# Start-up of the retention layer: loading of the first three token tiles and head-0 weights, and the order of stages in the first trips of the unit loop

A Trainium2 kernel in Tile, reviewed for correctness before it was run.

## The reference

~~~python
import math
import jax, jax.numpy as jnp
from jax import lax
import numpy as np
D_MODEL = 1024
BATCH = 1
SEQ = 1024
DEPTH = 2
CHUNK = 64
N_A_LAYERS = DEPTH // 2
N_B_LAYERS = DEPTH - N_A_LAYERS
RET_HEADS = 8
RET_QK_DIM = D_MODEL // RET_HEADS
RET_V_DIM = 2 * RET_QK_DIM
RET_QK_WIDTH = RET_HEADS * RET_QK_DIM
RET_WIDTH = RET_HEADS * RET_V_DIM
RET_IN_WIDTH = 2 * RET_QK_WIDTH + 2 * RET_WIDTH
DIFF_HEADS = 8
DIFF_HEAD_DIM = D_MODEL // (2 * DIFF_HEADS)
DIFF_V_DIM = 2 * DIFF_HEAD_DIM
DIFF_QK_WIDTH = DIFF_HEADS * 2 * DIFF_HEAD_DIM
DIFF_WIDTH = DIFF_HEADS * DIFF_V_DIM
DIFF_IN_WIDTH = DIFF_QK_WIDTH + DIFF_WIDTH
KV_WIDTH = DIFF_QK_WIDTH + DIFF_WIDTH
ROPE_THETA = 10000.0
Q_BLOCK = 128
EPS = 1e-6
kernel_name = "yoco_retention_diffattn_sandwich"
def rmsnorm(x, g):
    xf = x.astype(jnp.float32)
    y = xf * lax.rsqrt(jnp.mean(xf * xf, axis=-1, keepdims=True) + EPS)
    return (y * g.astype(jnp.float32)).astype(x.dtype)
def rope(x):
    s, dim = x.shape[1], x.shape[-1]
    half = dim // 2
    inv = ROPE_THETA ** (-jnp.arange(half, dtype=jnp.float32) / half)
    ang = jnp.arange(s, dtype=jnp.float32)[:, None] * inv[None, :]
    shape = (1, s) + (1,) * (x.ndim - 3) + (half,)
    cos = jnp.cos(ang).reshape(shape)
    sin = jnp.sin(ang).reshape(shape)
    xf = x.astype(jnp.float32)
    x1, x2 = xf[..., :half], xf[..., half:]
    return jnp.concatenate([x1 * cos - x2 * sin, x1 * sin + x2 * cos], axis=-1).astype(x.dtype)
def retention(q, k, v):
    b, s, h, dk = q.shape
    dv = v.shape[-1]
    n = s // CHUNK
    log_gamma = jnp.log1p(-jnp.exp2(-5.0 - jnp.arange(h, dtype=jnp.float32)))
    pos = jnp.arange(CHUNK, dtype=jnp.float32)
    diff = pos[:, None] - pos[None, :]
    decay_mask = jnp.where(diff[None] >= 0,
                           jnp.exp(jnp.maximum(diff, 0.0)[None] * log_gamma[:, None, None]),
                           0.0)
    q_decay = jnp.exp((pos[None, :] + 1.0) * log_gamma[:, None])[:, :, None]
    k_decay = jnp.exp((CHUNK - 1.0 - pos[None, :]) * log_gamma[:, None])[:, :, None]
    chunk_decay = jnp.exp(CHUNK * log_gamma)[None, :, None, None]
    def to_chunks(t):
        return t.astype(jnp.float32).reshape(b, n, CHUNK, h, t.shape[-1]).transpose(1, 0, 3, 2, 4)
    qc = to_chunks(q)
    kc = to_chunks(k) * (dk ** -0.5)
    vc = to_chunks(v)
    scores = jnp.einsum('nbhid,nbhjd->nbhij', qc, kc) * decay_mask[None, None]
    intra = jnp.einsum('nbhij,nbhje->nbhie', scores, vc)
    def step(state, inp):
        q_i, k_i, v_i = inp
        inter = jnp.einsum('bhcd,bhde->bhce', q_i * q_decay, state)
        state = state * chunk_decay + jnp.einsum('bhcd,bhce->bhde', k_i * k_decay, v_i)
        return state, inter
    state0 = jnp.zeros((b, h, dk, dv), jnp.float32)
    _, inter = lax.scan(step, state0, (qc, kc, vc))
    o = (intra + inter).transpose(1, 0, 3, 2, 4).reshape(b, s, h, dv)
    mu = jnp.mean(o, axis=-1, keepdims=True)
    var = jnp.mean(jnp.square(o - mu), axis=-1, keepdims=True)
    return (o - mu) * lax.rsqrt(var + EPS)
def diff_attention(q, k, v, lam):
    b, s, h, _, dh = q.shape
    dv = v.shape[-1]
    nblk = s // Q_BLOCK
    scale = dh ** -0.5
    qb = q.reshape(b, nblk, Q_BLOCK, h, 2, dh).transpose(1, 0, 2, 3, 4, 5)
    kf = k.astype(jnp.float32)
    vf = v.astype(jnp.float32)
    key_chunk = jnp.arange(s) // CHUNK
    neg = jnp.finfo(jnp.float32).min
    def block(args):
        q_i, i = args
        q_chunk = (i * Q_BLOCK + jnp.arange(Q_BLOCK)) // CHUNK
        mask = key_chunk[None, :] <= q_chunk[:, None]
        sc = jnp.einsum('bqhtd,bkhtd->bhtqk', q_i.astype(jnp.float32), kf) * scale
        p = jax.nn.softmax(jnp.where(mask, sc, neg), axis=-1)
        w = p[:, :, 0] - lam * p[:, :, 1]
        return jnp.einsum('bhqk,bkhe->bqhe', w, vf)
    out = lax.map(block, (qb, jnp.arange(nblk)))
    return out.transpose(1, 0, 2, 3, 4).reshape(b, s, h, dv)
def setup_inputs(seed: int = 0) -> dict:
    key = jax.random.key(seed)
    ks = jax.random.split(key, 16)
    f32 = jnp.float32
    def nrm(k, shape, scale):
        return jax.random.normal(k, shape, f32) * scale
    return {
        "x": nrm(ks[0], (BATCH, SEQ, D_MODEL), 1.0),
        "pre_norm": 1.0 + nrm(ks[1], (DEPTH, D_MODEL), 0.02),
        "post_norm": 1.0 + nrm(ks[2], (DEPTH, D_MODEL), 0.02),
        "w_in_a": nrm(ks[3], (N_A_LAYERS, D_MODEL, RET_IN_WIDTH), D_MODEL ** -0.5),
        "w_out_a": nrm(ks[4], (N_A_LAYERS, RET_WIDTH, D_MODEL), RET_WIDTH ** -0.5),
        "kv_norm": 1.0 + nrm(ks[5], (D_MODEL,), 0.02),
        "w_kv": nrm(ks[6], (D_MODEL, KV_WIDTH), D_MODEL ** -0.5),
        "w_in_b": nrm(ks[7], (N_B_LAYERS, D_MODEL, DIFF_IN_WIDTH), D_MODEL ** -0.5),
        "lam_q1": nrm(ks[8], (N_B_LAYERS, DIFF_HEAD_DIM), 0.1),
        "lam_k1": nrm(ks[9], (N_B_LAYERS, DIFF_HEAD_DIM), 0.1),
        "lam_q2": nrm(ks[10], (N_B_LAYERS, DIFF_HEAD_DIM), 0.1),
        "lam_k2": nrm(ks[11], (N_B_LAYERS, DIFF_HEAD_DIM), 0.1),
        "sub_norm_b": 1.0 + nrm(ks[12], (N_B_LAYERS, DIFF_V_DIM), 0.02),
        "w_out_b": nrm(ks[13], (N_B_LAYERS, DIFF_WIDTH, D_MODEL), DIFF_WIDTH ** -0.5),
    }
def reference(x, pre_norm, post_norm, w_in_a, w_out_a, kv_norm, w_kv, w_in_b,
              lam_q1, lam_k1, lam_q2, lam_k2, sub_norm_b, w_out_b):
    b, s, _ = x.shape
    k_shared = None
    v_shared = None
    for layer in range(DEPTH):
        h = rmsnorm(x, pre_norm[layer])
        if layer < N_A_LAYERS:
            proj = h @ w_in_a[layer]
            q = proj[..., :RET_QK_WIDTH].reshape(b, s, RET_HEADS, RET_QK_DIM)
            k = proj[..., RET_QK_WIDTH:2 * RET_QK_WIDTH].reshape(b, s, RET_HEADS, RET_QK_DIM)
            v = proj[..., 2 * RET_QK_WIDTH:2 * RET_QK_WIDTH + RET_WIDTH].reshape(b, s, RET_HEADS, RET_V_DIM)
            gate = proj[..., 2 * RET_QK_WIDTH + RET_WIDTH:]
            o = retention(rope(q), rope(k), v).reshape(b, s, RET_WIDTH)
            y = (o.astype(x.dtype) * jax.nn.silu(gate)) @ w_out_a[layer]
        else:
            j = layer - N_A_LAYERS
            if k_shared is None:
                kv = rmsnorm(x, kv_norm) @ w_kv
                k_shared = rope(kv[..., :DIFF_QK_WIDTH].reshape(b, s, DIFF_HEADS, 2, DIFF_HEAD_DIM))
                v_shared = kv[..., DIFF_QK_WIDTH:].reshape(b, s, DIFF_HEADS, DIFF_V_DIM)
            lambda_init = 0.8 - 0.6 * math.exp(-0.3 * layer)
            lam = (jnp.exp(jnp.sum(lam_q1[j].astype(jnp.float32) * lam_k1[j].astype(jnp.float32)))
                   - jnp.exp(jnp.sum(lam_q2[j].astype(jnp.float32) * lam_k2[j].astype(jnp.float32)))
                   + lambda_init)
            proj = h @ w_in_b[layer - N_A_LAYERS]
            q = rope(proj[..., :DIFF_QK_WIDTH].reshape(b, s, DIFF_HEADS, 2, DIFF_HEAD_DIM))
            gate = proj[..., DIFF_QK_WIDTH:]
            o = diff_attention(q, k_shared, v_shared, lam)
            o = rmsnorm(o, sub_norm_b[j]) * (1.0 - lambda_init)
            o = o.reshape(b, s, DIFF_WIDTH).astype(x.dtype)
            y = (o * jax.nn.silu(gate)) @ w_out_b[j]
        x = x + rmsnorm(y, post_norm[layer])
    return x
_drawn_inputs = setup_inputs
def setup_inputs(seed=0):
    import zlib
    import numpy as np
    out = dict(_drawn_inputs(seed))
    spreads = {}
    factors = {'kv_norm': 3.019, 'lam_k1': 8.0, 'lam_q2': 8.0, 'sub_norm_b': 5.363}
    for name, (base, spread) in spreads.items():
        noise = np.random.default_rng([zlib.crc32(name.encode()), seed]).standard_normal(out[name].shape)
        drawn = base * np.exp(spread * noise) if base else spread * noise
        out[name] = __import__('jax').numpy.asarray(drawn.astype(out[name].dtype))
    for name, factor in factors.items():
        out[name] = (out[name] * factor).astype(out[name].dtype)
    return out
~~~

## The kernel before

This version passed the check below.

~~~python
import math
from contextlib import ExitStack
from itertools import islice
import numpy as np
import concourse.bass as bass
import concourse.tile as tile
from concourse import mybir
from concourse._compat import with_exitstack
from concourse.masks import make_identity
F32 = mybir.dt.float32
F32R = mybir.dt.float32r
AF = mybir.ActivationFunctionType
ALU = mybir.AluOpType
AX = mybir.AxisListType
P = 128
D = 1024
S = 1024
NC = S // P
NS = D // P
H = 8
DV = 256
EPS = 1e-6
LAM_INIT = 0.8 - 0.6 * math.exp(-0.3 * 1)
NEG = -3.0e38
def f32(ap):
    return ap.bitcast(F32)
@with_exitstack
def yoco_kernel(ctx: ExitStack, tc: tile.TileContext, a: dict):
    nc = tc.nc
    const = ctx.enter_context(tc.tile_pool(name="const", bufs=1))
    sb = ctx.enter_context(tc.tile_pool(name="sb", bufs=1))
    dram = ctx.enter_context(tc.tile_pool(name="dram", bufs=1, space=bass.MemoryType.DRAM))
    psum = ctx.enter_context(tc.tile_pool(name="psum", bufs=1, space=bass.MemoryType.PSUM))
    ogd = dram.tile([S, 2 * D], F32, name="ogd")
    y0d = dram.tile([S, D], F32, name="y0d")
    x2d = dram.tile([S, D], F32, name="x2d")
    og2d = dram.tile([S, D], F32, name="og2d")
    gd = dram.tile([S, D], F32, name="gd")
    uid = iter(range(1 << 30))
    BUFS = {"x": 4, "w": 12, "wa": 4, "st": 4, "k": 6, "v": 3, "m": 48, "u": 3}
    def sbuf(tag, shape, dt, nm):
        return sb.tile(shape, dt, name=f"{nm}_{next(uid)}", tag=tag, bufs=BUFS[tag])
    def xt(shape, nm, dt=F32R):
        return sbuf("x", shape, dt, nm)
    def wt(shape, nm, dt=F32R):
        return sbuf("w", shape, dt, nm)
    def wta(shape, nm, dt=F32R):
        return sbuf("wa", shape, dt, nm)
    def st_(shape, nm):
        return sbuf("st", shape, F32, nm)
    def kt(shape, nm, dt=F32):
        return sbuf("k", shape, dt, nm)
    def sm(n):
        return sbuf("m", [P, n], F32, "m")
    PB = {"g": 2, "s2": 2, "s": 2}
    def ps(tag, n=512):
        return psum.tile([P, n], F32, name=f"p{tag}_{next(uid)}", tag=tag, bufs=PB[tag])
    gains = const.tile([P, 25], F32, name="gains")
    g_pre0, g_pre1, g_kv, g_sub = gains[:, 0:8], gains[:, 8:16], gains[:, 16:24], gains[:, 24:25]
    ident = const.tile([P, P], F32, name="ident")
    mhalf = const.tile([P, 4], F32, name="mhalf")
    rstd = const.tile([P, NC], F32, name="rstd")
    def split(hi, lo, src, scale=None):
        if scale is None:
            nc.scalar.activation(hi, src, AF.Copy)
            nc.vector.tensor_tensor(out=lo, in0=src, in1=f32(hi), op=ALU.subtract)
        else:
            nc.scalar.activation(hi, src, AF.Copy, scale=scale)
            nc.vector.scalar_tensor_tensor(
                out=lo, in0=src, scalar=scale, in1=f32(hi), op0=ALU.mult, op1=ALU.subtract
            )
    def mm3(out, ops, first=True, last=True):
        n = 3 * len(ops)
        i = 0
        for lh, ll, rh, rl in ops:
            for l, r in ((lh, rh), (lh, rl), (ll, rh)):
                nc.tensor.matmul(out, l, r, start=(first and i == 0), stop=(last and i == n - 1))
                i += 1
    def rsqrt(out, in_, mul, add, n=1):
        t = sm(n)
        nc.vector.tensor_scalar(out=t, in0=in_, scalar1=mul, scalar2=add, op0=ALU.mult, op1=ALU.add)
        nc.gpsimd.tensor_tensor(out=out, in0=t, in1=mhalf[:, 0:n], op=ALU.pow)
    tabA = const.tile([P, 2 * S], F32, name="tabA", tag="tab")
    cosA = tabA[:, 0 : NC * 64].rearrange("p (c d) -> p c d", c=NC)
    ssinA = tabA[:, NC * 64 : NC * 192].rearrange("p (c e d) -> p c e d", c=NC, e=2)
    mask = tabA[:, 1536:1664]
    avec, svec, s2vec = (tabA[:, o : o + NC * H].rearrange("p (c h) -> p c h", c=NC) for o in (1664, 1728, 1792))
    dvs = tabA[:, 1856 : 1856 + 2 * H].rearrange("p (a h) -> p a h", a=2)
    xT = [[xt([P, NS, 512], f"xT{th}{hl}") for hl in range(2)] for th in range(2)]
    def load_x(c, parts=1):
        th, o = c // 4, (c % 4) * P
        n = NS // parts
        st = st_([P, NS, P], "stx")
        for i in range(parts):
            sl = slice(i * n, (i + 1) * n)
            nc.sync.dma_start(st[:, sl], a["xT"][c, :, sl])
            split(xT[th][0][:, sl, o : o + P], xT[th][1][:, sl, o : o + P], st[:, sl])
    def stats_x(c):
        xr = st_([P, D], "xr")
        nc.sync.dma_start(xr, a["x"][c * P : (c + 1) * P, :])
        junk = kt([P, D], "junk")
        ssq = sm(1)
        nc.scalar.activation(junk, xr, AF.Square, accum_out=ssq)
        r = rstd[:, c : c + 1]
        rsqrt(r, ssq, 1.0 / D, EPS)
        nc.vector.tensor_scalar(out=avec[:, c, :], in0=dvs[:, 0, :], scalar1=r, scalar2=r, op0=ALU.mult, op1=ALU.mult)
        nc.vector.tensor_scalar(out=svec[:, c, :], in0=dvs[:, 1, :], scalar1=r, scalar2=None, op0=ALU.mult)
        nc.vector.tensor_tensor(out=s2vec[:, c, :], in0=svec[:, c, :], in1=svec[:, c, :], op=ALU.mult)
    def load_qkv(h, s, tiles):
        w = wt([P, 2, 512], f"wq{h}{s}")
        tiles.append(w)
        st = st_([P, 512], "stw")
        nc.sync.dma_start(st, a["wa"][h, s, :, 0:512])
        split(w[:, 0, :], w[:, 1, :], st, g_pre0[:, s : s + 1])
    def load_gate(h, s, tiles):
        if s % 4 == 0:
            w = wta([P, 4, 2, 256], f"wg{h}{s}")
            tiles += [w[:, i] for i in range(4)]
        st = st_([P, 2, 256], "stg")
        nc.sync.dma_start(st, a["wa"][h, s : s + 2, :, 512:768].rearrange("s p c -> p s c"))
        for i in range(2):
            split(tiles[s + i][:, 0], tiles[s + i][:, 1], st[:, i], g_pre0[:, s + i : s + i + 1])
    def load_wa(h):
        wq, wg = [], []
        for s in range(NS):
            load_qkv(h, s, wq)
            if s % 2 == 1:
                load_gate(h, s - 1, wg)
        return wq, wg
    nc.sync.dma_start(gains, a["gains"])
    load_x(0, parts=2)
    wq, wg = [], []
    load_qkv(0, 0, wq)
    load_qkv(0, 1, wq)
    load_x(1)
    for s in range(2, NS):
        load_qkv(0, s, wq)
    make_identity(nc, ident)
    nc.vector.memset(mhalf, -0.5)
    nc.sync.dma_start(dvs, a["dvs"])
    nc.sync.dma_start(cosA, a["cosA"])
    nc.sync.dma_start(ssinA, a["ssinA"])
    stats_x(0)
    for s in range(0, NS, 2):
        load_gate(0, s, wg)
    nc.sync.dma_start(mask, a["mask"])
    load_x(2)
    stats_x(1)
    w_next = (wq, wg)
    def xs(c, s):
        th, o = c // 4, (c % 4) * P
        return xT[th][0][:, s, o : o + P], xT[th][1][:, s, o : o + P]
    def gemm_qkv(pqs, wq, slabs):
        for s in slabs:
            for c, pq in pqs:
                mm3(pq, [(*xs(c, s), wq[s][:, 0, :], wq[s][:, 1, :])], s == 0, s == NS - 1)
    def rotate(u):
        c = u["c"]
        pq, pp, wg = u["pq"], u["pp"], u["wg"]
        a1 = kt([P, 1024], "a1")
        r1, r2 = kt([P, 1024], "r1", F32R), kt([P, 768], "r2", F32R)
        t1, t2, qk, og = (a1[:, i * 256 : i * 256 + 256] for i in range(4))
        u.update(qk=qk, qkT=t1, sc=t2[:, 0:P], og=og)
        u["v"] = r1[:, 0:512].rearrange("p (a d) -> p a d", a=2)
        u["us"] = r1[:, 512:1024].rearrange("p (a d) -> p a d", a=2)
        u["kk"], u["qq"], u["ss"] = (r2[:, i * 256 : i * 256 + 256].rearrange("p (a d) -> p a d", a=2) for i in range(3))
        q4 = pq[:, 0:256].rearrange("p (f e d) -> p f e d", f=2, e=2)
        o4 = lambda t: t.rearrange("p (e f d) -> p f e d", e=2, f=2)
        cb = cosA[:, c, :].unsqueeze(1).unsqueeze(1).to_broadcast([P, 2, 2, 64])
        snb = ssinA[:, c].unsqueeze(2).to_broadcast([P, 2, 2, 64])
        nc.vector.tensor_tensor(out=o4(t1), in0=q4, in1=cb, op=ALU.mult)
        nc.vector.tensor_tensor(out=o4(t2), in0=q4[:, ::-1], in1=snb, op=ALU.mult)
        nc.gpsimd.tensor_tensor(out=qk, in0=t1, in1=t2, op=ALU.add)
        split(u["v"][:, 0, :], u["v"][:, 1, :], pq[:, 256:512], avec[:, c, u["h"] : u["h"] + 1])
    def gate_and_transpose(u):
        c, qk, qkT = u["c"], u["qk"], u["qkT"]
        pgt = u["pp"][:, 0:256]
        mm3(pgt, [(*xs(c, s), u["wg"][s][:, 0, :], u["wg"][s][:, 1, :]) for s in range(NS)])
        pt = ps("s", 256)
        nc.tensor.transpose(pt[:, 0:P], qk[:, 0:P], ident)
        nc.tensor.transpose(pt[:, P:256], qk[:, P:256], ident)
        nc.scalar.activation(qkT, pt, AF.Copy)
        nc.scalar.activation(u["og"], pgt, AF.Silu, scale=rstd[:, c : c + 1])
        if c < NC - 1:
            kk = u["kk"]
            nc.scalar.activation(kk[:, 0, :], qk[:, P:256], AF.Copy)
            nc.gpsimd.tensor_tensor(out=kk[:, 1, :], in0=qk[:, P:256], in1=f32(kk[:, 0, :]), op=ALU.subtract)
        if c > 0:
            qq = u["qq"]
            nc.scalar.activation(qq[:, 0, :], qkT[:, 0:P], AF.Copy)
            nc.gpsimd.tensor_tensor(out=qq[:, 1, :], in0=qkT[:, 0:P], in1=f32(qq[:, 0, :]), op=ALU.subtract)
    def score(u):
        qkT, sc, ss = u["qkT"], u["sc"], u["ss"]
        pS = ps("s", P)
        nc.tensor.matmul(pS, qkT[:, P:256], qkT[:, 0:P], start=True, stop=True)
        nc.vector.tensor_tensor(out=sc, in0=pS, in1=mask, op=ALU.mult)
        nc.scalar.activation(ss[:, 0, :], sc, AF.Copy)
        nc.vector.tensor_tensor(out=ss[:, 1, :], in0=sc, in1=f32(ss[:, 0, :]), op=ALU.subtract)
    state = {}
    def combine(u):
        h, c = u["h"], u["c"]
        v, us, kk, qq, ss, og = (u[x] for x in ("v", "us", "kk", "qq", "ss", "og"))
        g128 = (1.0 - 2.0 ** (-5.0 - h)) ** P
        pU, pk = u["pp"][:, 512:768], u["pp"][:, 768:1024]
        U = state.get("U")
        ops = [(ss[:, 0, :], ss[:, 1, :], v[:, 0, :], v[:, 1, :])]
        if c > 0:
            nc.scalar.activation(us[:, 0, :], U, AF.Copy, scale=g128)
            nc.vector.scalar_tensor_tensor(
                out=us[:, 1, :], in0=U, scalar=g128, in1=f32(us[:, 0, :]), op0=ALU.mult, op1=ALU.subtract
            )
            ops.append((qq[:, 0, :], qq[:, 1, :], us[:, 0, :], us[:, 1, :]))
        mm3(pU, ops)
        if c < NC - 1:
            mm3(pk, [(kk[:, 0, :], kk[:, 1, :], v[:, 0, :], v[:, 1, :])])
            Un = sbuf("u", [P, 256], F32, "U")
            if c == 0:
                nc.vector.tensor_copy(Un, pk)
            else:
                nc.vector.scalar_tensor_tensor(out=Un, in0=U, scalar=g128, in1=pk, op0=ALU.mult, op1=ALU.add)
            state["U"] = Un
        st6, mv, r = sm(6), sm(2), sm(1)
        nc.vector.bn_stats(st6, pU)
        nc.vector.bn_aggr(mv, st6)
        rsqrt(r, mv[:, 1:2], s2vec[:, c, h : h + 1], EPS)
        nc.vector.scalar_tensor_tensor(out=og, in0=pU, scalar=mv[:, 0:1], in1=og, op0=ALU.subtract, op1=ALU.mult)
        nc.vector.tensor_scalar(
            out=og, in0=og, scalar1=r, scalar2=svec[:, c, h : h + 1], op0=ALU.mult, op1=ALU.mult
        )
        nc.sync.dma_start(ogd[c * P : (c + 1) * P, h * DV : (h + 1) * DV], og)
    prev = None
    early = [ps("g"), ps("g")]
    gemm_qkv(list(enumerate(early)), w_next[0], range(NS))
    for i in range(H * NC):
        h, c = divmod(i, NC)
        if c == 0:
            wq, wg = w_next
        u = {"h": h, "c": c, "wg": wg, "pp": ps("s2", 1024)}
        u["pq"] = early[i] if i < 2 else ps("g")
        if i >= 2:
            gemm_qkv([(c, u["pq"])], wq, range(0, NS // 2))
        if prev:
            score(prev)
        if i >= 2:
            gemm_qkv([(c, u["pq"])], wq, range(NS // 2, NS))
        rotate(u)
        if prev:
            combine(prev)
        gate_and_transpose(u)
        prev = u
        if h == 0 and c + 2 < NC:
            if c + 3 < NC:
                load_x(c + 3)
            stats_x(c + 2)
        if c == (1 if h else 5) and h + 1 < H:
            w_next = load_wa(h + 1)
    score(prev)
    combine(prev)
    def load_wo(src, f, gain, hi, lo):
        st = st_([P, D], "sto")
        nc.sync.dma_start(st, src[f * P : (f + 1) * P, :])
        split(hi, lo, st, gain)
        return hi, lo
    def transposed(dst_h, dst_l, src):
        for q in range(2):
            pt = ps("s2", 512)
            for j in range(4):
                f = q * 4 + j
                nc.tensor.transpose(pt[:, j * P : (j + 1) * P], src[:, f * P : (f + 1) * P], ident)
            pv = pt.rearrange("p (j q) -> p j q", j=4)
            split(dst_h[:, q * 4 : q * 4 + 4, :], dst_l[:, q * 4 : q * 4 + 4, :], pv)
    def run(steps, lags):
        for i in range(NC + max(lags)):
            for f, lag in zip(steps, lags):
                if 0 <= i - lag < NC:
                    f(i - lag)
    gp0 = const.tile([P, D], F32, name="gp0", tag="gp")
    nc.sync.dma_start(gp0, a["post"][0:1, :].to_broadcast([P, D]))
    xw = [xt([P, 4, D], f"xw{hl}") for hl in range(2)]
    wo0 = [load_wo(a["woa"], f, None, xw[0][:, f, :], xw[1][:, f, :]) for f in range(4)]
    def wo_pair():
        w = wta([P, 2, D], "wo")
        return w[:, 0], w[:, 1]
    wo0 += [load_wo(a["woa"], f, None, *wo_pair()) for f in range(4, 8)]
    wo1 = []
    x2T = []
    T = {}
    def prep(grp, t):
        og = st_([P, D], "og")
        nc.sync.dma_start(og, ogd[t * P : (t + 1) * P, grp * D : (grp + 1) * D])
        oh, ol = kt([P, NS, P], "oh", F32R), kt([P, NS, P], "ol", F32R)
        transposed(oh, ol, og)
        T[t] = [og, oh, ol]
    def gemm0(t):
        og, oh, ol = T.pop(t)
        y = kt([P, D], "y")
        for hf in range(2):
            py = ps("g")
            cs = slice(hf * 512, hf * 512 + 512)
            mm3(py, [(oh[:, f, :], ol[:, f, :], wo0[f][0][:, cs], wo0[f][1][:, cs]) for f in range(8)])
            nc.scalar.activation(y[:, cs], py, AF.Copy)
        nc.sync.dma_start(y0d[t * P : (t + 1) * P, :], y)
        f = 8 + t
        wo1.append(load_wo(a["woa"], f, None, *((wt([P, D], "woh"), wt([P, D], "wol")) if t < 6 else wo_pair())))
    def gemm1(t):
        ts_ = slice(t * P, (t + 1) * P)
        og, oh, ol = T[t]
        y = kt([P, D], "y")
        nc.sync.dma_start(y, y0d[ts_, :])
        xr = st_([P, D], "xr")
        nc.sync.dma_start(xr, a["x"][ts_, :])
        for hf in range(2):
            py = ps("g")
            cs = slice(hf * 512, hf * 512 + 512)
            mm3(py, [(oh[:, f, :], ol[:, f, :], wo1[f][0][:, cs], wo1[f][1][:, cs]) for f in range(8)])
            nc.vector.tensor_tensor(out=y[:, cs], in0=py, in1=y[:, cs], op=ALU.add)
        ssq, r = sm(1), sm(1)
        nc.scalar.activation(og, y, AF.Square, accum_out=ssq)
        rsqrt(r, ssq, 1.0 / D, EPS)
        nc.vector.scalar_tensor_tensor(out=y, in0=y, scalar=r, in1=gp0, op0=ALU.mult, op1=ALU.mult)
        nc.vector.tensor_tensor(out=xr, in0=y, in1=xr, op=ALU.add)
        nc.sync.dma_start(x2d[ts_, :], xr)
        ssq2, r2 = sm(1), sm(1)
        nc.scalar.activation(og, xr, AF.Square, accum_out=ssq2)
        rsqrt(r2, ssq2, 1.0 / D, EPS)
        nc.scalar.activation(y, xr, AF.Copy, scale=r2)
        T[t] = y
    def fin1(t):
        th, o = t // 4, (t % 4) * P
        if t % 4 == 0:
            x2T.append([xt([P, NS, 512], f"x2T{th}{hl}") for hl in range(2)])
        transposed(x2T[th][0][:, :, o : o + P], x2T[th][1][:, :, o : o + P], T.pop(t))
    run([lambda t: prep(0, t), gemm0], [0, 1])
    tabB = const.tile([P, 2 * S], F32, name="tabB", tag="tab")
    rot = tabB[:, 1024:1792].rearrange("p (a d) -> p a d", a=3)
    cosB = tabB[:, 0 : NC * 32].rearrange("p (c d) -> p c d", c=NC)
    ssinB = tabB[:, NC * 32 : NC * 96].rearrange("p (c e d) -> p c e d", c=NC, e=2)
    nc.sync.dma_start(cosB, a["cosB"])
    nc.sync.dma_start(ssinB, a["ssinB"])
    gp1 = const.tile([P, D], F32, name="gp1", tag="gp")
    nc.sync.dma_start(gp1, a["post"][1:2, :].to_broadcast([P, D]))
    nlam = const.tile([P, 1], F32, name="nlam")
    gsub = const.tile([P, 1], F32, name="gsub")
    gq = const.tile([P, NS], F32, name="gq")
    nc.vector.tensor_scalar(out=gq, in0=g_pre1, scalar1=0.125, scalar2=None, op0=ALU.mult)
    def lambdas():
        lam = st_([P, 256], "lam")
        nc.sync.dma_start(lam, a["lam"].to_broadcast([P, 256]))
        le = sm(2)
        lp = st_([P, 2, 64], "lp")
        lv = lam.rearrange("p (a b d) -> p a b d", a=2, b=2)
        nc.vector.tensor_tensor(out=lp, in0=lv[:, :, 0, :], in1=lv[:, :, 1, :], op=ALU.mult)
        nc.vector.tensor_reduce(out=le, in_=lp, axis=AX.X, op=ALU.add)
        nc.scalar.activation(le, le, AF.Exp)
        nc.vector.tensor_tensor(out=nlam, in0=le[:, 1:2], in1=le[:, 0:1], op=ALU.subtract)
        nc.vector.tensor_scalar(out=nlam, in0=nlam, scalar1=-LAM_INIT, scalar2=None, op0=ALU.add)
        nc.vector.tensor_scalar(out=gsub, in0=g_sub, scalar1=1.0 - LAM_INIT, scalar2=None, op0=ALU.mult)
    def load_gate_b(half, s, w):
        st = st_([P, 512], "stb")
        nc.sync.dma_start(st, a["wbg"][half, s])
        split(w[:, 0, :], w[:, 1, :], st, g_pre1[:, s : s + 1])
        return w
    def load_head(h, s):
        st = st_([P, 384], "stb")
        nc.sync.dma_start(st, a["wbh"][h, s])
        w = wt([P, 2, 384], f"wbh{h}{s}")
        split(w[:, 0, 0:P], w[:, 1, 0:P], st[:, 0:P], gq[:, s : s + 1])
        split(w[:, 0, P:], w[:, 1, P:], st[:, P:], g_kv[:, s : s + 1])
        return w
    def x2s(c, s):
        th, o = c // 4, (c % 4) * P
        return x2T[th][0][:, s, o : o + P], x2T[th][1][:, s, o : o + P]
    def gemm_piece(pq, w, c, s):
        mm3(pq, [(*x2s(c, s), w[s][:, 0, :], w[s][:, 1, :])], s == 0, s == NS - 1)
    w_next = []
    def slab(w, s):
        if w == 1:
            w_next.append(load_gate_b(1, s, wt([P, 2, 512], f"wbg1{s}")))
        elif w < 2 + H:
            w_next.append(load_head(w - 2, s))
    def ahead(w, c, s):
        if s == 0 and 1 <= c <= 4:
            slab(w, c - 1)
        if c == NC - 1 and s < 4:
            slab(w, 4 + s)
    def gate_unit(half, c):
        pq = ps("g")
        for s in range(NS):
            gemm_piece(pq, w_cur, c, s)
            ahead(half + 1, c, s)
        vg = kt([P, 512], "vg")
        nc.scalar.activation(vg, pq, AF.Silu)
        nc.sync.dma_start(gd[c * P : (c + 1) * P, half * 512 : half * 512 + 512], vg)
    for i in range(NC + 1):
        if i < NC:
            prep(1, i)
        if i > 0:
            gemm1(i - 1)
        if i > 1:
            fin1(i - 2)
        if i in (3, 5):
            wg2 = wta([P, 2, 2, 512], "wbg")
            w_next += [load_gate_b(0, i - 3 + k, wg2[:, k]) for k in range(2)]
    w_next += [load_gate_b(0, s, wt([P, 2, 512], f"wbg0{s}")) for s in range(4, NS)]
    w_cur, w_next = w_next, []
    gate_unit(0, 0)
    fin1(NC - 1)
    for u in range(1, 2 * NC):
        if u == NC:
            w_cur, w_next = w_next, []
        gate_unit(u // NC, u % NC)
    lambdas()
    groups = {}
    def group(h, c):
        key = (h, c // 4)
        if key not in groups:
            qk = wta([P, 2, 2, 512], f"qk{h}{c}")
            v = sbuf("v", [P, 4, P], F32, f"v{h}{c}")
            groups[key] = qk, v
        return groups[key]
    def rotate_b(h, c, pq):
        qk, v = group(h, c)
        r = rot
        x4 = pq[:, 0:256].rearrange("p (x e d) -> p x e d", x=4, e=2)
        o4 = lambda t: t.rearrange("p (x e d) -> p x e d", x=4, e=2)
        cb = cosB[:, c, :].unsqueeze(1).unsqueeze(1).to_broadcast([P, 4, 2, 32])
        snb = ssinB[:, c].unsqueeze(1).to_broadcast([P, 4, 2, 32])
        nc.vector.tensor_tensor(out=o4(r[:, 0]), in0=x4, in1=cb, op=ALU.mult)
        nc.vector.tensor_tensor(out=o4(r[:, 1]), in0=x4[:, :, ::-1], in1=snb, op=ALU.mult)
        nc.gpsimd.tensor_tensor(out=r[:, 2], in0=r[:, 0], in1=r[:, 1], op=ALU.add)
        nc.scalar.activation(v[:, c % 4], pq[:, 256:384], AF.Copy)
        return h, c, r
    def transpose_b(h, c, r):
        qk, v = group(h, c)
        o = (c % 4) * P
        pt = ps("s", 256)
        for i in range(2):
            nc.tensor.transpose(pt[:, i * P : (i + 1) * P], r[:, 2, i * P : (i + 1) * P], ident)
        pv = pt.rearrange("p (x k) -> p x k", x=2)
        split(qk[:, :, 0, o : o + P], qk[:, :, 1, o : o + P], pv)
    def scores(u):
        h, b, nk = u["h"], u["b"], u["nk"]
        q, qs = groups[h, b // 4][0][:, 0], slice(b % 4 * P, b % 4 * P + P)
        sc = [ps("s2", 1024) for t in range(2)]
        for c0 in range(0, nk, 512):
            n = min(512, nk - c0)
            k = groups[h, c0 // 512][0][:, 1]
            for i, (ql, kl) in enumerate(((0, 0), (0, 1), (1, 0))):
                for t in range(2):
                    rows = slice(t * 64, t * 64 + 64)
                    nc.tensor.matmul(
                        sc[t][:, c0 : c0 + n], q[rows, ql, qs], k[rows, kl, 0:n], start=(i == 0), stop=(i == 2)
                    )
        nm, s_ = sm(2), sm(2)
        pr = [kt([P, D], f"pr{t}") for t in range(2)]
        for t in range(2):
            nc.vector.memset(sc[t][0:64, nk - 64 : nk], NEG)
            nc.vector.tensor_reduce(out=nm[:, t : t + 1], in_=sc[t][:, :nk], axis=AX.X, op=ALU.max, negate=True)
            nc.scalar.activation(pr[t][:, :nk], sc[t][:, :nk], AF.Exp, bias=nm[:, t : t + 1], accum_out=s_[:, t : t + 1])
        rc, cf = sm(2), sm(1)
        nc.vector.reciprocal(rc, s_)
        nc.vector.tensor_scalar(out=cf, in0=s_[:, 0:1], scalar1=rc[:, 1:2], scalar2=nlam, op0=ALU.mult, op1=ALU.mult)
        w = pr[0][:, :nk]
        nc.vector.scalar_tensor_tensor(out=w, in0=pr[1][:, :nk], scalar=cf, in1=w, op0=ALU.mult, op1=ALU.add)
        u.update(w=w, rc=rc)
    def turn(u, i):
        w = u["w"]
        if i == 0:
            u["wT"] = kt([P, D], "wT")
        k0, k1 = i * 512, min(u["nk"], i * 512 + 512)
        if k0 >= k1:
            return
        pt = ps("s")
        for k in range(k0, k1, P):
            nc.tensor.transpose(pt[:, k - k0 : k - k0 + P], w[:, k : k + P], ident)
        nc.scalar.activation(u["wT"][:, k0:k1], pt[:, : k1 - k0], AF.Copy)
    valued = set()
    def values(u):
        h, b, wT, rc = u["h"], u["b"], u["wT"], u["rc"]
        valued.add((h, b))
        po = ps("s", P)
        for kb in range(b + 1):
            v = groups[h, kb // 4][1]
            nc.tensor.matmul(po, wT[:, kb * P : (kb + 1) * P], v[:, kb % 4], start=(kb == 0), stop=(kb == b))
        o = sbuf("u", [P, 2, P], F32, "o")
        sq, r = sm(1), sm(1)
        nc.scalar.activation(o[:, 0], po, AF.Copy, scale=rc[:, 0:1])
        nc.scalar.activation(o[:, 1], o[:, 0], AF.Square, accum_out=sq)
        rsqrt(r, sq, 1.0 / P, EPS)
        nc.gpsimd.tensor_tensor(out=o[:, 1], in0=o[:, 0], in1=r.to_broadcast([P, P]), op=ALU.mult)
        nc.sync.dma_start(og2d[b * P : (b + 1) * P, h * P : (h + 1) * P], o[:, 1])
    def attend(blocks):
        blocks = [{"h": h, "b": b, "nk": (b + 1) * P} for h, b in blocks]
        a_, b_ = None, None
        for u in blocks + [None, None]:
            pieces = []
            if u:
                pieces.append(lambda: scores(u))
            if a_:
                pieces.append(lambda: values(a_))
            if b_:
                pieces.append(lambda: turn(b_, 0))
                if b_["nk"] > 512:
                    pieces.append(lambda: turn(b_, 1))
            yield pieces
            a_, b_ = b_, u
    wob = {}
    def load_wob(f, hi, lo):
        wob[f] = load_wo(a["wob"], f, gsub, hi, lo)
    def out_prep(t):
        assert (H - 1, t) in valued
        ts_ = slice(t * P, (t + 1) * P)
        og, g = st_([P, D], "og"), st_([P, D], "g")
        nc.sync.dma_start(og, og2d[ts_, :])
        nc.sync.dma_start(g, gd[ts_, :])
        nc.vector.tensor_tensor(out=og, in0=og, in1=g, op=ALU.mult)
        oh, ol = (w.rearrange("p (f q) -> p f q", f=NS) for w in wo_pair())
        for q in range(2):
            pt = ps("s")
            for j in range(4):
                f = q * 4 + j
                nc.tensor.transpose(pt[:, j * P : (j + 1) * P], og[:, f * P : (f + 1) * P], ident)
            pv = pt.rearrange("p (j q) -> p j q", j=4)
            split(oh[:, q * 4 : q * 4 + 4, :], ol[:, q * 4 : q * 4 + 4, :], pv)
        T[t] = oh, ol
    def out_gemm(t):
        ts_ = slice(t * P, (t + 1) * P)
        oh, ol = T.pop(t)
        y = kt([P, D], "y")
        xr = st_([P, D], "xr")
        nc.sync.dma_start(xr, x2d[ts_, :])
        sq2, sq, r = sm(2), sm(1), sm(1)
        junk = spare
        for hf in range(2):
            cs = slice(hf * 512, hf * 512 + 512)
            py = ps("g")
            for f in range(8):
                mm3(py, [(oh[:, f, :], ol[:, f, :], wob[f][0][:, cs], wob[f][1][:, cs])], f == 0, f == 7)
                yield
            nc.scalar.activation(junk, py, AF.Square, accum_out=sq2[:, hf : hf + 1])
            nc.vector.tensor_tensor(out=y[:, cs], in0=py, in1=gp1[:, cs], op=ALU.mult)
        nc.vector.tensor_tensor(out=sq, in0=sq2[:, 0:1], in1=sq2[:, 1:2], op=ALU.add)
        rsqrt(r, sq, 1.0 / D, EPS)
        for hf in range(2):
            cs = slice(hf * 512, hf * 512 + 512)
            nc.vector.scalar_tensor_tensor(out=y[:, cs], in0=y[:, cs], scalar=r, in1=xr[:, cs], op0=ALU.mult, op1=ALU.add)
            nc.sync.dma_start(a["out"][ts_, cs], y[:, cs])
    def outs():
        for t in range(NC):
            if t + 1 < NC:
                out_prep(t + 1)
            yield from out_gemm(t)
    LAG = 2
    att = attend([(h, b) for h in range(H) for b in range(NC)])
    prev = None
    for i in range(H * NC):
        h, c = divmod(i, NC)
        if c == 0:
            w_cur, w_next = w_next, []
        pieces = next(att) if i >= LAG else []
        pq = ps("g", 384)
        for s in range(NS):
            gemm_piece(pq, w_cur, c, s)
            ahead(h + 3, c, s)
            if s == 4 and prev:
                transpose_b(*prev)
            if s % 2 == 1 and s // 2 < len(pieces):
                pieces[s // 2]()
        prev = rotate_b(h, c, pq)
        if h == H - 1:
            if c == 4:
                xw = [xt([P, 4, D], f"wob{hl}") for hl in range(2)]
            if 1 <= c <= 2:
                load_wob(c + 3, wt([P, D], "wobh"), wt([P, D], "wobl"))
            elif c >= 4:
                load_wob(c - 4, xw[0][:, c - 4], xw[1][:, c - 4])
    transpose_b(*prev)
    for f in range(6, 8):
        load_wob(f, wt([P, D], "wobh"), wt([P, D], "wobl"))
    spare = xt([P, 512], "spare", F32)
    out_prep(0)
    og_ = outs()
    for step in att:
        for p in step:
            p()
            for _ in range(3):
                next(og_, None)
    for _ in og_:
        pass
def _constants():
    f = np.float32
    tok = np.arange(S, dtype=f)
    def table(half):
        inv = np.power(f(10000.0), -np.arange(half, dtype=f) / f(half))
        ang = tok[:, None] * inv[None, :]
        return np.cos(ang), np.sin(ang)
    c, s = table(64)
    cosA = np.ascontiguousarray(c.reshape(NC, P, 64).transpose(1, 0, 2))
    s = s.reshape(NC, P, 64).transpose(1, 0, 2)
    ssinA = np.ascontiguousarray(np.stack([-s, s], axis=2))
    c, s = table(32)
    cosB = np.ascontiguousarray(c.reshape(NC, P, 32).transpose(1, 0, 2))
    s = s.reshape(NC, P, 32).transpose(1, 0, 2)
    ssinB = np.ascontiguousarray(np.stack([-s, s], axis=2))
    lg = np.log1p(-np.exp2(-5.0 - np.arange(H)))
    pos = np.arange(P)[:, None] + 1.0
    dvs = np.stack([np.exp(-pos * lg[None, :]) * P**-0.5, np.exp(pos * lg[None, :])], axis=1)
    mask = (np.arange(P)[None, :] >= np.arange(P)[:, None]).astype(f)
    return {
        "cosA": cosA.astype(f),
        "ssinA": ssinA.astype(f),
        "cosB": cosB.astype(f),
        "ssinB": ssinB.astype(f),
        "dvs": np.ascontiguousarray(dvs).astype(f),
        "mask": mask,
    }
def _layout(i):
    x = np.asarray(i["x"])[0]
    xT = x.reshape(NC, P, NS, P).transpose(0, 3, 2, 1)
    w = np.asarray(i["w_in_a"])[0]
    q = w[:, 0:1024].reshape(D, H, 2, 64)
    k = w[:, 1024:2048].reshape(D, H, 2, 64)
    qk = np.stack([q, k], axis=3)
    v = w[:, 2048:4096].reshape(D, H, DV)
    g = w[:, 4096:6144].reshape(D, H, DV)
    wa = np.concatenate([qk.reshape(D, H, 256), v, g], axis=2)
    wa = wa.reshape(NS, P, H, 768).transpose(2, 0, 1, 3)
    wi = np.asarray(i["w_in_b"])[0]
    wkv = np.asarray(i["w_kv"])
    wbg = wi[:, 1024:].reshape(NS, P, 2, 512).transpose(2, 0, 1, 3)
    cols = [wi[:, :1024], wkv[:, :1024], wkv[:, 1024:]]
    wbh = np.stack([m.reshape(NS, P, H, P) for m in cols], axis=3).transpose(2, 0, 1, 3, 4).reshape(H, NS, P, 384)
    pre = np.asarray(i["pre_norm"])
    cols = [pre[0].reshape(NS, P).T, pre[1].reshape(NS, P).T, np.asarray(i["kv_norm"]).reshape(NS, P).T]
    cols.append(np.asarray(i["sub_norm_b"]).reshape(P, 1))
    lam = [np.asarray(i[k]).reshape(1, 64) for k in ("lam_q1", "lam_k1", "lam_q2", "lam_k2")]
    return {
        "x": x,
        "xT": xT,
        "wa": wa,
        "woa": np.asarray(i["w_out_a"])[0],
        "wbg": wbg,
        "wbh": wbh,
        "wob": np.asarray(i["w_out_b"])[0],
        "gains": np.concatenate(cols, axis=1),
        "post": np.asarray(i["post_norm"]),
        "lam": np.concatenate(lam, axis=1),
    }
def kernel(**inputs):
    import concourse.bacc as bacc
    from concourse.bass_utils import run_bass_kernel_spmd
    host = {**_layout(inputs), **_constants()}
    nc = bacc.Bacc("TRN2", target_bir_lowering=False, num_devices=1)
    arrays, aps = {}, {}
    for name, v in host.items():
        v = np.ascontiguousarray(v)
        arrays[f"in_{name}"] = v
        aps[name] = nc.dram_tensor(f"in_{name}", v.shape, mybir.dt.from_np(v.dtype), kind="ExternalInput").ap()
    aps["out"] = nc.dram_tensor("out_0", (S, D), F32, kind="ExternalOutput").ap()
    with tile.TileContext(nc) as tc:
        yoco_kernel(tc, aps)
    r = run_bass_kernel_spmd(nc, [arrays], core_ids=[0])
    return np.asarray(r.results[0]["out_0"]).reshape(1, S, D)
~~~

## The change

The start of the kernel is limited by loading, so the first three token tiles now arrive slab by slab together with the matching head-0 weight slab, through a new host layout `xE`. The QKV products of three units, not two, can then advance with every slab that lands; the third accumulator borrows a PSUM slot of tag `s`. The gate product is separated from the transposes, so that in the first trips its matmuls fill the time in which the tensor engine would wait for rotation, scoring and state work. From the fourth unit on, the order is essentially the old steady state.

~~~diff
--- before.py
+++ after.py
@@ -86,16 +86,14 @@
     mask = tabA[:, 1536:1664]
     avec, svec, s2vec = (tabA[:, o : o + NC * H].rearrange("p (c h) -> p c h", c=NC) for o in (1664, 1728, 1792))
     dvs = tabA[:, 1856 : 1856 + 2 * H].rearrange("p (a h) -> p a h", a=2)
     xT = [[xt([P, NS, 512], f"xT{th}{hl}") for hl in range(2)] for th in range(2)]
-    def load_x(c, parts=1):
+    E = 3
+    def load_x(c):
         th, o = c // 4, (c % 4) * P
-        n = NS // parts
         st = st_([P, NS, P], "stx")
-        for i in range(parts):
-            sl = slice(i * n, (i + 1) * n)
-            nc.sync.dma_start(st[:, sl], a["xT"][c, :, sl])
-            split(xT[th][0][:, sl, o : o + P], xT[th][1][:, sl, o : o + P], st[:, sl])
+        nc.sync.dma_start(st, a["xT"][c])
+        split(xT[th][0][:, :, o : o + P], xT[th][1][:, :, o : o + P], st)
     def stats_x(c):
         xr = st_([P, D], "xr")
         nc.sync.dma_start(xr, a["x"][c * P : (c + 1) * P, :])
         junk = kt([P, D], "junk")
@@ -126,27 +124,33 @@
             load_qkv(h, s, wq)
             if s % 2 == 1:
                 load_gate(h, s - 1, wg)
         return wq, wg
-    nc.sync.dma_start(gains, a["gains"])
-    load_x(0, parts=2)
     wq, wg = [], []
-    load_qkv(0, 0, wq)
-    load_qkv(0, 1, wq)
-    load_x(1)
-    for s in range(2, NS):
-        load_qkv(0, s, wq)
+    for s in range(NS):
+        st = st_([P, D], "st0")
+        xe, w0 = st[:, 0 : E * P], st[:, 512:1024]
+        nc.sync.dma_start(xe, a["xE"][s])
+        nc.sync.dma_start(w0, a["wa"][0, s, :, 0:512])
+        if s == 0:
+            nc.sync.dma_start(gains, a["gains"])
+        split(xT[0][0][:, s, 0 : E * P], xT[0][1][:, s, 0 : E * P], xe)
+        w = wt([P, 2, 512], f"wq0{s}")
+        split(w[:, 0, :], w[:, 1, :], w0, g_pre0[:, s : s + 1])
+        wq.append(w)
+        if s == 4:
+            nc.sync.dma_start(dvs, a["dvs"])
+            nc.sync.dma_start(cosA, a["cosA"])
+            nc.sync.dma_start(ssinA, a["ssinA"])
     make_identity(nc, ident)
     nc.vector.memset(mhalf, -0.5)
-    nc.sync.dma_start(dvs, a["dvs"])
-    nc.sync.dma_start(cosA, a["cosA"])
-    nc.sync.dma_start(ssinA, a["ssinA"])
     stats_x(0)
     for s in range(0, NS, 2):
         load_gate(0, s, wg)
     nc.sync.dma_start(mask, a["mask"])
-    load_x(2)
     stats_x(1)
+    load_x(E)
+    stats_x(2)
     w_next = (wq, wg)
     def xs(c, s):
         th, o = c // 4, (c % 4) * P
         return xT[th][0][:, s, o : o + P], xT[th][1][:, s, o : o + P]
@@ -171,12 +175,16 @@
         nc.vector.tensor_tensor(out=o4(t1), in0=q4, in1=cb, op=ALU.mult)
         nc.vector.tensor_tensor(out=o4(t2), in0=q4[:, ::-1], in1=snb, op=ALU.mult)
         nc.gpsimd.tensor_tensor(out=qk, in0=t1, in1=t2, op=ALU.add)
         split(u["v"][:, 0, :], u["v"][:, 1, :], pq[:, 256:512], avec[:, c, u["h"] : u["h"] + 1])
-    def gate_and_transpose(u):
-        c, qk, qkT = u["c"], u["qk"], u["qkT"]
-        pgt = u["pp"][:, 0:256]
-        mm3(pgt, [(*xs(c, s), u["wg"][s][:, 0, :], u["wg"][s][:, 1, :]) for s in range(NS)])
+    def gate(u, s0, s1):
+        c, pgt = u["c"], u["pp"][:, 0:256]
+        for s in range(s0, s1):
+            mm3(pgt, [(*xs(c, s), u["wg"][s][:, 0, :], u["wg"][s][:, 1, :])], s == 0, s == NS - 1)
+        if s1 == NS:
+            u["pgt"] = pgt
+    def transpose_qk(u):
+        c, qk, qkT, pgt = u["c"], u["qk"], u["qkT"], u["pgt"]
         pt = ps("s", 256)
         nc.tensor.transpose(pt[:, 0:P], qk[:, 0:P], ident)
         nc.tensor.transpose(pt[:, P:256], qk[:, P:256], ident)
         nc.scalar.activation(qkT, pt, AF.Copy)
@@ -228,28 +236,42 @@
             out=og, in0=og, scalar1=r, scalar2=svec[:, c, h : h + 1], op0=ALU.mult, op1=ALU.mult
         )
         nc.sync.dma_start(ogd[c * P : (c + 1) * P, h * DV : (h + 1) * DV], og)
     prev = None
-    early = [ps("g"), ps("g")]
+    early = [ps("g"), ps("g"), ps("s")]
     gemm_qkv(list(enumerate(early)), w_next[0], range(NS))
     for i in range(H * NC):
         h, c = divmod(i, NC)
         if c == 0:
             wq, wg = w_next
         u = {"h": h, "c": c, "wg": wg, "pp": ps("s2", 1024)}
-        u["pq"] = early[i] if i < 2 else ps("g")
-        if i >= 2:
-            gemm_qkv([(c, u["pq"])], wq, range(0, NS // 2))
-        if prev:
+        if i < E:
+            u["pq"] = early[i]
+            if i < 2:
+                rotate(u)
+            gate(u, 0, 3)
+            if prev:
+                score(prev)
+            gate(u, 3, NS)
+            if prev:
+                combine(prev)
+            if i >= 2:
+                rotate(u)
+        else:
+            u["pq"] = ps("g")
+            gemm_qkv([(c, u["pq"])], wq, range(0, 2))
+            if i == E:
+                transpose_qk(prev)
+            gemm_qkv([(c, u["pq"])], wq, range(2, NS // 2))
             score(prev)
-        if i >= 2:
             gemm_qkv([(c, u["pq"])], wq, range(NS // 2, NS))
-        rotate(u)
-        if prev:
+            rotate(u)
             combine(prev)
-        gate_and_transpose(u)
+            gate(u, 0, NS)
+        if i != E - 1:
+            transpose_qk(u)
         prev = u
-        if h == 0 and c + 2 < NC:
+        if h == 0 and 1 <= c < NC - 2:
             if c + 3 < NC:
                 load_x(c + 3)
             stats_x(c + 2)
         if c == (1 if h else 5) and h + 1 < H:
@@ -636,8 +658,9 @@
     lam = [np.asarray(i[k]).reshape(1, 64) for k in ("lam_q1", "lam_k1", "lam_q2", "lam_k2")]
     return {
         "x": x,
         "xT": xT,
+        "xE": xT[:3].transpose(2, 1, 0, 3).reshape(NS, P, 3 * P),
         "wa": wa,
         "woa": np.asarray(i["w_out_a"])[0],
         "wbg": wbg,
         "wbh": wbh,
~~~

## The check

The check is the build for the chip, then a run in the instruction-level simulator with its race detector on. The run must end, and the outputs must be finite and agree with the reference within bounds. The ways it can end:

A. it passes
B. a data race: two accesses to the same memory (SBUF, PSUM or DRAM) that nothing orders, a PSUM bank conflict among them
C. a semaphore race: a wait that different increments can meet, or an increment or clear that is not ordered with a wait and can change what the wait sees
D. deadlock or hang: instructions wait on each other for ever, whether the build finds the cycle, the simulator stops, or the run times out
E. NaN or inf turns up in an output or on the way
F. wrong values: finite, but they differ from the reference by more than the check allows
G. a read of memory that was never written or still holds another tile's data, or an access out of bounds
H. the build refuses the kernel: no space, an operand or instruction that the hardware rules do not allow, or a check of the builder such as low-precision accumulation
I. the chip stops the program with an error

## The review, before the run

**PSUM slots.** This is the riskiest part. `early = [ps("g"), ps("g"), ps("s")]` takes one of the two `s` slots from the first GEMM until `rotate(u)` of unit 2.
- In that span the other `s` tiles are first written in the order pt0, pS0, pt1, pS1. Each has its only reader inside the same `transpose_qk` or `score` call, so one slot is enough.
- `rotate(u2)` in trip 2 depends only on `early[2]`, the tables, `avec` and `k` slots. It frees the slot before pt2 and pS2 in trip 3.
- This relies on slots coming from a free pool and not a strict ring. In a ring, pS0 would wait for unit 2's rotation. Tile allocates from free slots, so there is no cycle.
- `ps("s")` is 512 fp32, which is one bank and the size `turn` already uses. The total stays 2 + 4 + 2 = 8 banks.
- Tag `g`: the tile of trip 3 needs `early[0]` or `early[1]`, both read by rotations in trips 0 and 1.
- Tag `s2`: `gate(u, 0, 3)` of trip 2 now writes pp2 before `combine(u1)`. The slot it needs is pp0, whose last reader is `combine(u0)` in trip 1.

**Accumulation groups.** `gate` passes `s == 0, s == NS - 1` to `mm3`, so there is one start and one stop over 24 matmuls. Between its two parts only `score` matmuls run, into an `s` bank. pU and pk are in the second bank of `pp`. The transposes of trip 3 fall inside the open QKV group in a `g` bank but write an `s` bank. No second start clears a bank with an open group.

**SBUF tag `k`, 6 slots.** The first writes are junk0–2, a1_0, r1_0, r2_0, a1_1, r1_1, r2_1, junk3, a1_2, r1_2, junk4, r2_2, a1_3, r1_3, r2_3. At a1_1 and r1_1 five long-lived tiles exist. r2_1 comes after `combine(u0)` has ended three of them. junk4 now falls between the `kt` call of r2_2 and its first write in trip 3, which is harmless because the slot is taken at first write. In trip 3, u2's three tiles plus a1_3 and r1_3 make five, and `combine(u2)` precedes r2_3.

**Tags `st`, `w` and `wa`.** The eight `st0` tiles are each drained by their own splits. Columns 384:512 are neither written nor read. `load_wa(1)` still stalls on `w` (8 live + 4 free of 12) until trip 7, as before. No other `st` user follows it in head 0, because the last `stats_x(7)` is traced earlier in trip 5.

**Coverage of units.** `load_x(E)` gives tile 3. Trips 1–4 load tiles 4–7, and `1 <= c < NC - 2` gives stats 3–7 in trips 1–5. Stats 0–2 come before the loop. Every `avec[:, c]`, `rstd` and `svec` column is produced before its reader, so no tile is skipped.

**Order inside a unit.** Unit 2 skips its transposes in trip 2 (`if i != E - 1`) and gets them once in trip 3 (`if i == E: transpose_qk(prev)`), before `score(prev)` and `combine(prev)`. `u["pgt"]` is set when `s1 == NS`, always earlier. `combine` runs in the order 0, 1, 2, so `state["U"]` is carried correctly.

**Layout.** `xT` is (c, p, s, q). `xT[:3].transpose(2, 1, 0, 3)` is (s, p, c, q), so `xE[s]` column c·128+q matches `xT[0][hl][:, s, 0 : E * P]` with offset o = 128c. `st[:, 512:1024]` matches `wa[0, s, :, 0:512]`.

**Initialisation.** The DMA of `gains` is traced before the first scaled split. `dvs`, `cosA` and `ssinA` are loaded at s == 4, and `mhalf` and `ident` come before `stats_x(0)` and the first transpose.

**Numerics and dtypes.** The same three-product split, F32R outputs and order over slabs are kept within each accumulator.

**Least trusted place.** The long hold of one `s` slot by `early[2]`, with every score and transpose of units 0 and 1 going through the other slot. Counted through, it closes.

Chances: A 93%, B 1%, C 0.5%, D 2.5%, E 0.5%, F 1%, G 0.5%, H 0.8%, I 0.2%.

Forecast: A

## The result

The version passed the check. It also gave the right result on a Trainium2 chip.

## Which parts matter

Each of these was run through the same check:

- the change without its part at lines 147 to 149 (from `load_x(2)`) of the kernel before: read memory that it had not written, or went out of bounds ("RuntimeError: Attempt to read data for sbuf tensor xT00_0_76 (id: 11) accessed memory that's uninitialized")

## Why

The change holds because each edit that takes work from one place adds it in another, and the longer holds still fit their slots.

**Coverage of token tiles.** The slab loop writes columns 0:384 of `xT[0]` (`split(xT[0][0][:, s, 0 : E * P], ...)`), which are tiles 0 to 2. The unit loop now starts loading at trip 1 (`1 <= c < NC - 2`), so `load_x(c + 3)` covers tiles 4 to 7 and `stats_x(c + 2)` covers 3 to 7. Tile 3 and the statistics of tile 2 therefore depend on `load_x(E)` and `stats_x(2)` before the loop.

The run with that part left out confirms this for tile 3. With the old `load_x(2)` kept and the two new lines absent, columns 384:512 of `xT[0]` have no writer. The simulator reported a read of uninitialised memory in `xT00_0_76`, which is `xT[0][0]`. In that version `avec[:, 2]`, `svec[:, 2]` and `rstd[:, 2]` also have no writer. The report names one tensor only, and leaving out `stats_x(2)` alone was not run.

**The borrowed `s` slot.** `early = [ps("g"), ps("g"), ps("s")]` holds one of two `s` slots until `rotate(u)` in trip 2. Meanwhile the transposes and scores of units 0 and 1 share the other slot: pt0, pS0, pt1, pS1. Each is read and finished inside its own `transpose_qk` or `score`, so one slot is enough. pt2 comes only in trip 3, after the rotation in code order. The pass shows that the build found no cycle. A second `s` tile written before pt0 and held until unit 2's rotation would leave pt0 without a slot, while that rotation needs a `k` slot that `combine` of unit 0 frees, and that combine needs pt0 and pS0. That was not run.

**The split accumulation.** `mm3(..., s == 0, s == NS - 1)` keeps one start and one stop over the 24 gate matmuls, although `score(prev)` comes between them in the first trips. The score writes an `s` bank and `combine` uses the second bank of `pp`, so no start clears the open gate bank. With the default `first=True, last=True` for each slab, every slab would overwrite the sum and only the last would remain: finite but wrong. Not run.

**Reuse of `pp`.** There are two `s2` slots. `gate(u, 0, 3)` of trip 2 needs the slot of unit 0's `pp`, whose last readers are in `combine(prev)` of trip 1. That stands earlier in the code and does not depend on unit 2.

**Deferred transposes.** Unit 2 skips them by `if i != E - 1` and gets them in trip 3 by `if i == E: transpose_qk(prev)`, before `score(prev)` reads `qkT` and `combine(prev)` reads `kk` and `qq`. Dropping the second line would leave `kk`, `qq` and `og` of unit 2 unwritten, and `score` would read the rotation's `t1`, whose bytes `qkT` shares. Not run.

**Layout.** `xT[:3].transpose(2, 1, 0, 3)` gives slab, partition, tile, token. Column `c * 128 + q` then matches the offset `o = (c % 4) * P` that `xs` uses. Swapping the last two axes would give finite wrong values. Not run.

The evidence does not show how much start-up time is saved, nor how much slack each slot count has.

## On a chip

The result states that this version also gave the right result on a Trainium2 chip, so correctness there rests on that run and not on the simulator alone. The skill's PSUM page says that `has_written` bits persist from earlier kernels; the changed gate code does not rely on them, because its first matmul passes `start`. Nothing shown gives a time on the chip.

## The review in hindsight

The forecast was right. Two steps decided it. The first was the count of `s` tiles in first-write order (pt0, pS0, pt1, pS1) against the one slot left free by `early[2]`. It also stated its condition, that slots come from a free pool, and the passing build agrees with it.

The second was the coverage count: "`load_x(E)` gives tile 3. Trips 1–4 load tiles 4–7". The run with a part left out bears directly on that sentence: without that line the read of `xT[0][0]` is uninitialised. The review also listed statistics 0 to 2 as made before the loop, which accounts for the other line of the same part.

It named the borrowed `s` slot as the least trusted place, and nothing shown tests that place by itself beyond the pass. No real flaw stands out.

## What to carry to other kernels

When a prologue is made longer or shorter, list every index that prologue and loop write between them and compare the list with every index read. Here one pair of lines before the loop pays for a loop whose loads start one trip later, and without them the simulator met unwritten memory. When an accumulation is cut into pieces, check that start is set only on the first matmul of the first piece and that nothing in between starts a group in the same PSUM bank and quadrant, since the skill's PSUM page says a second start clears the first group's bits without an error.
